# A change to a kernel

A Trainium2 kernel in raw Bass. Each change is traced through the code before it is run; then its result is given, and at the end why.

## The inputs

From the reference program:

~~~python
D_MODEL = 1024
BATCH = 1
SEQ = 256
DEPTH = 2
HEAD_DIM = 64
ROPE_THETA = 10000.0
Q_BLOCK = 128
LN_EPS = 1e-5
NSA_HEADS = 8
NSA_KV_HEADS = 2
NSA_GROUP = NSA_HEADS // NSA_KV_HEADS
CMP_BLOCK = 32
CMP_STRIDE = 16
CMP_HIDDEN = 2 * HEAD_DIM
SLC_BLOCK = 64
SLC_TOPN = 16
WINDOW = 512
FORCE_BONUS = 1.0e4
MOBA_HEADS = 8
MOBA_BLOCK = 256
MOBA_TOPK = 3
MOBA_Q_BLOCK = 32
SB_HEADS = 16
N_GROUPS = 4
EXPERTS_PER_GROUP = 4
N_EXPERTS = N_GROUPS * EXPERTS_PER_GROUP
TOPK_IN_GROUP = 2
EXPERT_HIDDEN = 256
DEEPNORM_ALPHA = float((2 * DEPTH) ** 0.25)
DEEPNORM_BETA = float((8 * DEPTH) ** -0.25)
N_EVEN = (DEPTH + 1) // 2
N_ODD = DEPTH // 2
NSA_Q_W = NSA_HEADS * HEAD_DIM
NSA_KV_W = NSA_KV_HEADS * HEAD_DIM
NSA_GATE_W = 3 * NSA_HEADS
MOBA_W = MOBA_HEADS * HEAD_DIM
EVEN_WIDTHS = (NSA_Q_W, NSA_KV_W, NSA_KV_W, NSA_KV_W, NSA_KV_W, NSA_KV_W, NSA_KV_W,
               NSA_GATE_W, MOBA_W, MOBA_W, MOBA_W)
EVEN_IN_W = sum(EVEN_WIDTHS)
EVEN_OUT_W = NSA_Q_W + MOBA_W
def setup_inputs(seed=0):
    out = dict(first_inputs(seed))
    for name, value in second_inputs(seed + 1).items():
        if name != "x":
            out[name + "_2"] = value
    return out
def setup_inputs(seed=0):
    import zlib
    import numpy as np
    out = dict(_drawn_inputs(seed))
    spreads = {}
    factors = {'nsa_cmp_pos_k': 34.641,
     'nsa_cmp_pos_v': 4.882,
     'moe_b_grp': 5.964,
     'moe_b_rt': 3.05,
     'gla_fwd_gate_b_2': 3.784,
     'gla_norm_w_2': 9.542,
     'router_group_b_2': 19.604,
     'router_expert_b_2': 4.121,
     'final_norm_w_2': 8.102,
     'norm2_w_2': 3.534}
    for name, (base, spread) in spreads.items():
        noise = np.random.default_rng([zlib.crc32(name.encode()), seed]).standard_normal(out[name].shape)
        drawn = base * np.exp(spread * noise) if base else spread * noise
        out[name] = __import__('jax').numpy.asarray(drawn.astype(out[name].dtype))
    for name, factor in factors.items():
        out[name] = (out[name] * factor).astype(out[name].dtype)
    return out
~~~

## The kernel

This version passes the check below. Parts that the changes do not touch are left out, as marked.

~~~python
import itertools
import numpy as np
import concourse.bass as bass
from concourse import mybir
from concourse.alu_op_type import AluOpType as ALU
from contextlib import ExitStack
F32 = mybir.dt.float32
I32 = mybir.dt.int32
ACT = mybir.ActivationFunctionType
AX = mybir.AxisListType.X
P = 128
S = 256
T = S // P
D = 1024
KT = D // P
HD = 64
HALF = HD // 2
CH = 512
# ... lines 19 to 23 left out
RMS_EPS = 1e-6
SCALE = HD ** -0.5
# ... lines 26 to 37 left out
MOE = [(4, 256, 2, 20), (4, 256, 2, 20), (8, 512, 8, 36)]
# ... lines 39 to 42 left out
NMOE = len(MOE)
# ... lines 44 to 144 left out
def root_no(k, t):
    return tile_no(k, t) + (k > 4)
NORM_OF_XT = {1: 0, 2: 1, 3: 2, 4: 4, 5: 5}
def build(nc, a, out):
    ctx = ExitStack()
    with ctx:
        def sb(name, cols, dt=F32):
            return ctx.enter_context(nc.sbuf_tensor(name, [P, cols], dt))
        def sem(name):
            return ctx.enter_context(nc.semaphore(name))
        WEIGHTS = sb("weights", NSLOT * SLOT)
        CONSTS = sb("consts", CONST_W)
        X_ = sb("residual", T * D)
        XT_ = sb("x_transposed", KT * S)
        MIX = sb("mixed", T * D)
        NORM_ = sb("norm_params", 2 * 2 * D)
        PJ = sb("projected", 6208)
        QK = sb("heads_transposed", 14 * S)
        WK = sb("work", 4352)
        SMALL = sb("small_params", 2000)
        MISC = sb("misc", 2200)
# ... lines 166 to 168 left out
        BANKS = ctx.enter_context(nc.psum_tensor("bank", [P, 8 * CH], F32))
        BANK = [BANKS[:, i * CH:(i + 1) * CH] for i in range(8)]
# ... lines 171 to 175 left out
        X = X_[:, :].rearrange("p (t d) -> p t d", t=T)
# ... lines 177 to 179 left out
        NORM = NORM_[:, :].rearrange("p (b w d) -> p b w d", b=2, w=2)
# ... lines 181 to 188 left out
        def misc(n):
            misc_at[0] += n
            assert misc_at[0] <= 2200
            return MISC[:, misc_at[0] - n:misc_at[0]]
# ... lines 193 to 201 left out
        cos1, sin1, angle, turns = (misc(T * HALF) for _ in range(4))
        pos_f = misc(T)
        cmp_posT = misc(2 * NC16).rearrange("p (v c) -> p v c", v=2)
        stats = misc(T * 12).rearrange("p (t w) -> p t w", t=T)
        mean_var = misc(T * 2).rearrange("p (t w) -> p t w", t=T)
        veps, lnv, rstd, newton = (misc(8) for _ in range(4))
        shift = misc(T)
        NO_BIAS = misc(1)
        least = misc(8).rearrange("p (b t) -> p b t", b=4)
        psums = misc(8).rearrange("p (b t) -> p b t", b=4)
        rinv = misc(8).rearrange("p (b t) -> p b t", b=4)
# ... lines 213 to 221 left out
        norm_loaded = [sem("norm0_loaded"), sem("norm1_loaded")]
# ... lines 223 to 260 left out
        var_ready = sem("var_ready")
        rstd_ready = sem("rstd_ready")
        normed = sem("normed")
# ... lines 264 to 274 left out
        scale_ready = sem("scale_ready")
# ... lines 276 to 307 left out
        out_stored = sem("out_stored")
# ... lines 309 to 314 left out
        xc_dve = sem("xc_dve")
        silu_done = sem("silu_done")
        h_ready = sem("h_ready")
        hT_psum = sem("hT_psum")
        hT_ready = sem("hT_ready")
        y_psum = sem("y_psum")
        y1_psum = sem("y1_psum")
        xp_ready = sem("xp_ready")
        gate_w_cleared = sem("gate_w_cleared")
        extra_loaded = [sem("extra0_loaded"), sem("extra1_loaded")]
        extra_psum = sem("extra_psum")
        quarter_free = sem("quarter_free")
        last_quarter = [sem(f"last_quarter{f}") for f in range(4)]
        quarters_loaded = [sem(f"quarters{i}_loaded") for i in range(3)]
# ... lines 329 to 334 stand in the diff
        y1_ready = sem("y1_ready")
        acc_ready = sem("acc_ready")
        acc_half = sem("acc_half")
        GENERAL_SIGNALS = ("loaded", "psum", "act_done", "dve_done")
        general = [{k: sem(f"general{L}_" + k) for k in GENERAL_SIGNALS} for L in range(NMOE)]
        pj = PJ[:, 0:T * W_AB].rearrange("p (t n) -> p t n", t=T)
        qk = QK[:, :].rearrange("p (n s) -> p n s", s=S)
        kv2 = MIX[:, 0:4 * S].rearrange("p (v h s) -> p v h s", v=2, h=2)
        ROPE_TMP = [WK[:, 512 * i:512 * (i + 1)] for i in range(4)]
        SM = [WK[:, 512 * i:512 * (i + 1)] for i in range(2)]
        PR = [WK[:, 1024 + 512 * i:1024 + 512 * (i + 1)] for i in range(3)] + [XT_[:, 1024:1536]]
        PTS = [WK[:, 2560:3072], WK[:, 3072:3584], XT_[:, 0:512], XT_[:, 512:1024]]
        AB_PR = PR[0:3] + [NORM_[:, 3072:3456]]
        AB_PTS = PTS[0:2] + [WK[:, 3584:3968], WK[:, 3968:4352]]
        AB_ROPE_TMP = [NORM_[:, 2048 + 256 * i:2048 + 256 * (i + 1)] for i in range(4)]
        cmp_p_ = misc(2 * P)
        hid_g = misc(2 * 32)
        hid_t = misc(2 * 32)
        hidT = misc(2 * 32).rearrange("p (v n) -> p v n", v=2)
        kcT = misc(NC16)
        vc = misc(P)
        v_blocks = PJ[:, 5680:5680 + 512].rearrange("p (h d) -> p h d", h=8)
        cmp_p = cmp_p_.rearrange("p (t h n) -> p t h n", t=T, h=8)
        cmp_m = misc(16).rearrange("p (t h) -> p t h", t=T)
        cmp_pT_sb = misc(S)
# ... lines 360 to 375 left out
        sbV = PJ[:, 16 * S:16 * S + T * D].rearrange("p (t n) -> p t n", t=T)
# ... lines 377 to 380 left out
        SP_ = [WK[:, BL * (2 + i):BL * (3 + i)] for i in range(3)]
        WL = [WK[:, BL * (5 + i):BL * (6 + i)] for i in range(2)]
        GV, GG, AQ, AK, AV = (PJ[:, 1024 * i:1024 * (i + 1)].rearrange("p (t n) -> p t n", t=T) for i in range(5))
        W5 = PJ[:, 5120:6144]
        gqT, gkT = qk[:, 8:10, :], qk[:, 10:12, :]
        LR = QK[:, 12 * S:13 * S]
        W0, W1, W2, W3 = (WK[:, 1024 * i:1024 * (i + 1)] for i in range(4))
        by_tok = lambda w: w.rearrange("p (r t n) -> p r t n", r=2, t=T)
        by_key = lambda w: w.rearrange("p (r k s) -> p r k s", r=2, k=2)
        gw = GATE_W[:, :].rearrange("p (r n) -> p r n", r=2)
        decay = misc(16).rearrange("p (r k n) -> p r k n", r=2, k=2)
        state = MIX[:, 0:1536].rearrange("p (r k n v) -> p r k n v", r=2, k=2, n=3)
        att = W5.rearrange("p (i s) -> p i s", s=P)
        go_ms = misc(8)
# ... lines 395 to 401 stand in the diff
        XP = PJ[:, XC_COLS:XC_COLS + T * D].rearrange("p (t k c) -> p t k c", t=T, k=KT)
        PB, PW = QK[:, 0:512], QK[:, 512:1024]
        PWT = QK[:, 1024:1536].rearrange("p (a s) -> p a s", a=2)
        SPENT = CONST_W - 5 * CH
        EXTRA_PARTS = [[PJ[:, 4096:6144], QK[:, 1536:3584]],
                       [MIX[:, 0:2048], NORM_[:, 1024:2048], NORM_[:, 3072:4096]],
                       [CONSTS[:, SPENT:CONST_W], GATE_W[:, 0:CH], NORM_[:, 2048:3072]],
                       [XT_[:, 0:2048], X_[:, 0:2048]]]
        def extra_weights(c, n):
            pieces = [part[:, at:at + CH] for part in EXTRA_PARTS[c] for at in range(0, part.shape[1], CH)]
            return pieces[n]
        SUMS = slot(3)[:, 0:T * D].rearrange("p (t d) -> p t d", t=T)
        ZEROS = slot(3)[:, T * D:T * D + CH]
        XP_TILE = slot(4)[:, 0:KT * P].rearrange("p (k s) -> p k s", k=KT)
        WARM_UP = WK[:, 0:P]
        def hidden_rows(L, u):
            at, cols = (2 * CH // 4 * (u % 2), 2 * CH // 4) if L == 2 else (0, CH)
            return HT[:, at:at + cols].rearrange("p (f s) -> p f s", f=4)
        SG, HB = WK[:, 0:512], WK[:, 512:1024]
        HT = WK[:, 1024:1536]
        YS = WK[:, 1536:3584].rearrange("p (a h d) -> p a h d", a=2, h=2)
# ... lines 423 to 430 left out
        group_max, group_sum, max1, max2, tie_sum, gap_exp, weight1, weight2 = (work(T) for _ in range(8))
        place_, weight_by_place_ = (misc(T * 32) for _ in range(2))
        over_f = misc(2)
# ... lines 434 to 443 left out
        def _(sp):
# ... lines 445 to 451 left out
            def load_out(n, w, half):
                free_slot(n)
                if n < N_M0:
                    to = slot(n).rearrange("p (k c) -> p k c", k=KT)
                    cols = slice(half * CH, (half + 1) * CH)
                    for kv in range(2):
                        sp.dma_start(to[HD * kv:HD * kv + HD, 0:4, :], w[kv * S:(kv + 1) * S, cols].rearrange("(j d) c -> d j c", d=HD)
                                     ).then_inc(slot_loaded[n % NSLOT], 16)
                    sp.dma_start(to[:, 4:KT, :], w[2 * S:D, cols].rearrange("(k p) c -> p k c", p=P)).then_inc(slot_loaded[n % NSLOT], 16)
# ... lines 461 to 463 left out
            def load_norm(k, params):
                if k >= 2:
                    sp.wait_ge(normed, tile_no(k - 2, 1))
                for i, v in enumerate(params):
                    sp.dma_start(NORM[:, k % 2, i, :], v.partition_broadcast(P)).then_inc(norm_loaded[k % 2], 16)
# ... lines 469 to 482 left out
            def moe(L):
# ... lines 484 to 491 left out
                def load_in_quarters(i):
# ... lines 493 to 495 left out
                    for q in range(4):
                        cols = slice(q * quarter, (q + 1) * quarter)
                        if q < 3:
                            sp.wait_ge(quarter_free, 3 * i + q + 1)
                        for c in range(2):
# ... lines 501 to 503 left out
                            sp.dma_start(slot(n)[:, cols], expert_source(L, kind, 2 * u + c)[:, cols]
                                         ).then_inc(quarters_loaded[i] if q < 3 else slot_loaded[n % NSLOT], 16)
                def load_extra(c, parts):
                    for p, part in enumerate(EXTRA_PARTS[c]):
                        at, cols = sum(v.shape[1] for v in EXTRA_PARTS[c][:p]), part.shape[1]
                        if p in parts:
                            sp.dma_start(part, expert_source(L, "down", (G - 1) * 2 * units + c)[:, at:at + cols]).then_inc(extra_loaded[c // 2], 16)
                if L == 2:
# ... lines 512 to 520 left out
                    sp.wait_ge(logits_psum, T * NMOE)
                    load_extra(3, (0,))
                    sp.wait_ge(acc_begun, 1)
                    sp.wait_ge(xp_ready, T * NMOE)
# ... lines 525 to 532 left out
                if L == 2:
# ... lines 534 to 536 left out
                    for f in range(4):
                        for c in range(2):
                            n = chunk_no(L, per_group - 2 + c, True)
                            cols = slice(f * D, (f + 1) * D)
                            if f == 0:
                                sp.wait_ge(chunk_done, (G - 1) * per_group + (n - NSLOT + 1))
                            sp.dma_start(slot(n)[:, cols], expert_source(L, "down", G * 2 * units - 2 + c)[:, cols]).then_inc(last_quarter[f], 16)
# ... lines 544 to 557 left out
            for t in range(T):
                sp.dma_start(X[:, t, :], x_src[:, t, :]).then_inc(x_loaded, 16)
# ... lines 560 to 572 left out
            for L in range(NMOE):
# ... lines 574 to 593 left out
            moe(0)
            load_norm(1, (a["ln_ffn_g"][0], a["ln_ffn_b"][0]))
            for n, c in enumerate((4, 0, 2, 1, 3, 5)):
                load_cols(N_SB + n, a["sb_w_in"][0], c * CH, CH)
            load_norm(2, (a["ln_mix_g"][1], a["ln_mix_b"][1]))
            for half in range(2):
                load_out(N_SB + 6 + half, a["sb_w_out"][0], half)
            moe(1)
            load_norm(3, (a["ln_ffn_g"][1], a["ln_ffn_b"][1]))
            load_norm(4, (a["norm1_w_2"][0],))
            for c in range(7):
                load_cols(N_2 + c, a["w_in_2"][0], W2_COL0[c], W2_NCOLS[c])
            for half in range(2):
                load_out(N_2 + 7 + half, a["w_out_2"][0], half)
# ... lines 608 to 616 stand in the diff
            nc.gpsimd.memset(gw[0:2 * RANK, :, :], 0.0).then_inc(gate_w_cleared, 1)
            pool.wait_ge(normed, 10)
            nc.gpsimd.memset(LR[0:2 * RANK + 1, :], 1.0).then_inc(pool_step, 1)
        @block.tensor
        def _(pe):
            mm = nc.tensor.matmul
            def chunk_loaded(n):
                pe.wait_ge(slot_loaded[n % NSLOT], loaded_value(n))
            def by_k(x):
                return x.rearrange("p t (c k) -> p t k c", k=KT)
            def transpose_tile(src, t):
                for kt in range(KT):
                    i = nc.tensor.transpose(BANK[2 * t + kt // 4][:, (kt % 4) * P:(kt % 4 + 1) * P], src[:, t, kt, :], ident)
                    if kt % 4 == 3:
# ... lines 631 to 658 left out
            def project_first(n, seq, k, src, second_at):
                pe.wait_ge(proj_copied, seq - 1)
                pe.wait_ge(normed, tile_no(NORM_OF_XT[k], 0))
# ... lines 662 to 664 left out
                for t in range(T):
                    for kt in range(KT):
                        if t * KT + kt == second_at:
                            pe.wait_ge(normed, tile_no(NORM_OF_XT[k], 1))
# ... lines 669 to 721 left out
            def add_residual(L, t, half):
                pe.wait_ge(normed, tile_no(2 * L, t))
                mm(BANK[4 + 2 * t + half][:, :], const("alpha"), X[:, t, half * CH:(half + 1) * CH], start=False, stop=False)
            def seed_sum(t, half):
                return mm(BANK[4 + 2 * t + half][:, :], ident, X[:, t, half * CH:(half + 1) * CH], start=True, stop=False)
# ... lines 727 to 736 left out
            def out_and_route(L, k, n, kts):
# ... lines 738 to 759 left out
                transpose_tile(by_k(X), 0)
# ... lines 761 to 769 left out
                transpose_tile(by_k(X), 1)
# ... lines 771 to 784 left out
            def first_gather(L, t):
                E, W, cap = MOE[L][0], MOE[L][0] * SLOTS[L], CAP[L]
                WP, rows = E * cap, 2 * SLOTS[L]
                pe.wait_ge(xp_ready, T * L + t + 1)
# ... lines 789 to 799 left out
            def attention(jobs, first, pairs0, extras):
                dil = jobs[0][0] == "dil"
                pr_, pts = (PR, PTS) if dil else (AB_PR, AB_PTS)
                def scores(j):
                    J = first + j
# ... lines 805 to 816 left out
                def transposed(j):
                    J = first + j
# ... lines 819 to 866 left out
            for t in range(T):
                transpose_tile(by_k(X), t)
# ... lines 869 to 979 left out
            def moe(L):
                E, F, _, _ = MOE[L]
# ... lines 982 to 1023 left out
                def group(g, last):
# ... lines 1025 to 1066 left out
                    def down(u, a, half):
# ... lines 1068 to 1081 left out
                        if SPLIT[L]:
                            for f in range(step):
                                for e in range(2):
                                    for c in range(2):
                                        q = 2 * e + c
                                        s0 = n_slots * c + cap * a
                                        col = (e * step + f) * D + half * CH
                                        i = mm(BANK[2 + half][cap * q:cap * (q + 1), :], hT[:, e * step + f, s0:s0 + cap],
                                               slot(n + c)[:, col:col + CH], start=f == 0, stop=f == step - 1)
                        else:
                            for f in range(step):
                                if extra and u == units - 1:
                                    pe.wait_ge(last_quarter[f], 16 * 2)
                                for hh in range(2):
                                    for c in range(2):
                                        r0 = rows * ((u + hh) % 2) + n_slots * c
                                        col = f * D + hh * CH
# ... lines 1099 to 1111 left out
                    def scatter_last(u):
# ... lines 1113 to 1115 left out
                        for t in range(T):
                            for half in range(2):
                                i = mm(BANK[4 + 2 * t + half][:, :], PWT[:, block, t * P:(t + 1) * P], YS[:, block % 2, half, :], start=False, stop=True)
                            i.then_inc(acc_ready, 1)
                    def scatter(u, a, half):
# ... lines 1121 to 1130 left out
                        for t in (a,) if SPLIT[L] else range(T):
                            w = PWT[:, 0, t * P:(t + 1) * P] if SPLIT[L] else PWT[:, block, t * P:(t + 1) * P]
                            i = mm(BANK[4 + 2 * t + half][:, :], w, YS[:, block % 2, half, :], start=L < 2 and begun,
# ... lines 1134 to 1136 left out
                        if half == 1 and final:
                            i.then_inc(acc_ready, 1 if SPLIT[L] else 2)
                        elif half == 1 and last and SPLIT[L]:
                            i.then_inc(acc_ready, 1)
# ... lines 1141 to 1205 left out
                with pe.If(flag > 0):
# ... lines 1207 to 1213 left out
                    with pe.Fori(0, G * 2 * units) as n:
                        with pe.Fori(0, T) as t:
# ... lines 1216 to 1233 left out
                            for half in range(2):
                                for f in range(4):
                                    i = mm(BANKS[:, bass.ds(t * (2 * CH) + (4 + half) * CH, CH)], HT[:, f * P:(f + 1) * P],
                                           slot(2)[:, f * D + half * CH:f * D + (half + 1) * CH], start=False, stop=False)
# ... lines 1238 to 1241 left out
            moe(0)
            keep_clock_up(1, 1)
            project_first(N_SB, 6, 2, by_k(X), KT - 2)
# ... lines 1245 to 1307 left out
            moe(1)
# ... lines 1309 to 1340 left out
            for r in range(2):
                for ns in (((0, 1), (2,)) if r == 0 else ((3, 2), (1,))):
                    for k, n, hh in itertools.product(range(2), ns, range(2)):
                        rows = slice(GCH * (n % 2), GCH * (n % 2) + GCH)
# ... lines 1345 to 1349 left out
            def gla_scores(r, bank):
                for n in range(4):
                    for b in range(2):
                        h, t = b + 2 * (n % 2), n // 2
                        rows = slice(HD * b, HD * b + HD)
# ... lines 1355 to 1364 left out
            for t in range(T):
                for k in range(2):
                    cols = slice(k * P, (k + 1) * P)
                    for hh in range(2):
                        h = 2 * k + hh
                        mm(BANK[2 * t + hh][:, cols], att[:, hh * 4 + t * 2 + k, :], GV[:, t, h * P:(h + 1) * P], start=True, stop=False)
                    for r in range(2):
                        for cc in range(2):
# ... lines 1373 to 1376 left out
                            for hh in range(2):
                                rows = slice(HD * hh, HD * hh + HD)
                                i = mm(BANK[2 * t + hh][GCH * cc:GCH * cc + GCH, cols], qd[rows, r, k, n * GCH:(n + 1) * GCH],
# ... lines 1380 to 1411 left out
            moe(2)
        @block.scalar
        def _(act):
            ac = nc.scalar.activation
            steps = [0]
            def link(i):
                steps[0] += 1
                i.then_inc(act_step, 1)
                act.wait_ge(act_step, steps[0])
# ... lines 1421 to 1434 left out
            def take(seq, n, parts):
                act.wait_ge(chunk_done, n + 1)
                for b, o, rows, ncols, scale in parts:
# ... lines 1438 to 1441 left out
                    i = ac(o, src, ACT.Copy, scale=scale)
                i.then_inc(proj_copied, 1)
            def take_half(n, t, dst, scale, halves):
                if t == 0:
                    act.wait_ge(half_psum, halves)
                    ac(dst, BANK[6][:, :], ACT.Copy, scale=scale).then_inc(half_copied, 1)
                else:
                    act.wait_ge(chunk_done, n + 1)
                    ac(dst, BANK[7][:, :], ACT.Copy, scale=scale).then_inc(proj_copied, 1)
            def rstd_from(k, tiles=range(T)):
                for t in tiles:
                    act.wait_ge(var_ready, root_no(k, t))
                    link(ac(lnv[:, t:t + 1], veps[:, t:t + 1], ACT.Ln))
                    ac(rstd[:, t:t + 1], lnv[:, t:t + 1], ACT.Exp, scale=-0.5).then_inc(rstd_ready, 1)
# ... lines 1456 to 1461 left out
            for c in range(3):
                sc = -SCALE if c == 0 else 1.0
                take(c, c, [(t, pj[:, t, W_COL0[c]:W_COL0[c] + W_NCOLS[c]], P, W_NCOLS[c], sc) for t in range(T)])
                if c == 2:
                    act.wait_ge(proj_copied, 3)
                    ac(pj[:, :, C_GA:C_GA + 24], pj[:, :, C_GA:C_GA + 24], ACT.Exp, scale=-1.0).then_inc(gates_exp, 1)
# ... lines 1468 to 1479 left out
            ac(hid_t, hid_t, ACT.Exp, scale=-2.0 * float(np.sqrt(2.0 / np.pi))).then_inc(hid_exp, 1)
            act.wait_ge(qt_psum, 5)
            ac(qk[:, 5, :], BANK[0][:, 0:S], ACT.Copy).then_inc(qt_act, 1)
            def attention(jobs, first, extras):
                dil = jobs[0][0] == "dil"
                pr, pts = (PR, PTS) if dil else (AB_PR, AB_PTS)
                for s in range(len(jobs) + 3):
                    if s < len(jobs):
                        J = first + s
# ... lines 1489 to 1491 left out
                        for t, (c0, c1) in enumerate(((0, S), (S, 2 * S)) if dil else ((0, P), (P, 3 * P))):
                            i = ac(pr[J % 4][:, c0:c1], SM[J % 2][:, c0:c1], ACT.Exp, scale=-1.0,
                                   bias=least[:, J % 4, t:t + 1], accum_out=psums[:, J % 4, t:t + 1])
# ... lines 1495 to 1497 left out
                    if s >= 3:
                        J = first + s - 3
# ... lines 1500 to 1504 left out
            def cmp_exponent():
                act.wait_ge(cmp_exp_in, 1)
                ac(cmp_p, cmp_p, ACT.Exp, scale=-1.0).then_inc(cmp_exp, 1)
# ... lines 1508 to 1514 left out
            def moe(L, k):
                n = NORM_OF_XT[k]
                def normalised(t):
                    act.wait_ge(scale_ready, T * L + t + 1)
                    ac(XP[:, t, :, :], X[:, t, :].rearrange("p (c k) -> p k c", k=KT), ACT.Identity,
                       scale=rstd[:, t:t + 1], bias=shift[:, t:t + 1]).then_inc(xp_ready, 1)
                def scaled_rows(dst, src, kt):
                    return ac(dst, src, ACT.Identity, scale=feature_g[L][:, kt:kt + 1], bias=feature_b[L][:, kt:kt + 1])
                rstd_from(n, (0,))
                transpose_x(k, lambda: normalised(0))
                rstd_from(n, (1,))
# ... lines 1526 to 1557 left out
                def last_outputs(g, pair):
                    act.wait_ge(chunk_done, g * per_group + (n0 + first_chunk(units, "down", pair * units // pairs) + 2))
                    ac(YS[:, pair % 2, 1, :], BANK[3][:, :], ACT.Copy).then_inc(y1_ready, 1)
                def outputs(g, pair):
                    act.wait_ge(y_psum, g * pairs + (pair0 + pair + 1))
                    r0 = rows * (pair % 2) if rows < P else 0
                    ac(YS[r0:r0 + rows, (pair // 2 if rows < P else pair) % 2, 0, :], BANK[2][r0:r0 + rows, :], ACT.Copy).then_inc(y0_ready, 1)
# ... lines 1565 to 1606 left out
            moe(0, 1)
            rstd_from(1, (0,))
            transpose_x(2, lambda: rstd_from(1, (1,)))
# ... lines 1610 to 1616 left out
            for s in range(16 + 3):
                if s < 16:
# ... lines 1619 to 1622 left out
                    link(ac(AN[s % 2], AN[s % 2], ACT.Exp, scale=-1.0))
                    ac(AN[s % 2], AN[s % 2], ACT.Ln, bias=1.0).then_inc(z_log, 1)
# ... lines 1625 to 1632 left out
            moe(1, 3)
            def two_roots(t):
                rstd_from(3, (t,))
                rstd_from(4, (t,))
# ... lines 1637 to 1643 left out
            ac(W1, W1, ACT.Ln, bias=1.0).then_inc(gz_log, 1)
            take(14, N_2 + 2, [(0, gqT, P, CH, SCALE), (1, gkT, P, CH, 1.0)])
            def take_gla_half(c, t):
                dst, scale = ((GG, 1.0), (AQ, -SCALE), (AK, 1.0), (AV, 1.0))[c - 3]
                take_half(N_2 + c, t, dst[:, t, :], scale, c + 4)
# ... lines 1649 to 1652 left out
            ac(W2, W0, ACT.Exp, scale=-1.0).then_inc(eb_ready, 1)
            for r in range(2):
                for k in range(2):
                    for n in range(4):
                        end = n * GCH + (GCH - 1 if r == 0 else 0)
                        i = ac(by_key(W3)[:, r, k, n * GCH:(n + 1) * GCH], bs[:, r, k, n * GCH:(n + 1) * GCH], ACT.Exp,
                               scale=-1.0, bias=bs[:, r, k, end:end + 1])
# ... lines 1660 to 1666 left out
            for t in range(T):
                i = ac(by_tok2(W3)[:, t, :], GG[:, t, :], ACT.Exp, scale=-1.0)
# ... lines 1669 to 1672 left out
            for t in range(T):
                act.wait_ge(go_psum, t + 1)
                for par in range(2):
                    i = ac(by_tok2(W2)[:, t, :].rearrange("p (hh r v) -> p hh r v", hh=2, r=2)[:, :, par, :],
                           BANK[2 * t + par][:, 0:S].rearrange("p (hh v) -> p hh v", hh=2), ACT.Square)
                i.then_inc(go_square, 1)
            def dil_heads(m):
                for k in range(2):
                    act.wait_ge(qt_psum, 9 + 2 * m + k + 1)
                    ac(qk[:, 4 * m + 2 * k:4 * m + 2 * k + 2, :], BANK[4 + k][:, :].rearrange("p (n s) -> p n s", n=2), ACT.Copy).then_inc(qt_act, 1)
            dil_heads(0)
            act.wait_ge(var_ready, 2 * 5 + 1)
            link(ac(go_l, go_ms, ACT.Ln))
            ac(go_r, go_l, ACT.Exp, scale=-0.5).then_inc(rstd_ready, 1)
            take_gla_half(6, 0)
            dil_heads(1)
            for k in range(2):
                act.wait_ge(goT_psum, k + 1)
                i = ac(mixT[:, 2 * k:2 * k + 2, :], BANK[2 + k][:, :].rearrange("p (n s) -> p n s", n=2), ACT.Copy)
# ... lines 1692 to 1702 stand in the diff
            cp = nc.vector.tensor_copy
            steps = [0]
            def link(i):
                steps[0] += 1
                i.then_inc(dve_step, 1)
                dve.wait_ge(dve_step, steps[0])
            def transpose_x(k):
                dve.wait_ge(xt_psum, 4 * k + 4)
                cp(XT[:, 4:8, P:S], BANK[3][:, :].rearrange("p (k s) -> p k s", k=4)).then_inc(xt_dve, 1)
            def sharpen(r, v, q):
                link(tt(q, r, r, ALU.mult))
# ... lines 1714 to 1719 stand in the diff
                    i = nc.vector.bn_stats(stats[:, t, 6 * half:6 * half + 6], src)
                link(i)
            def ask_rstd(kind, t):
                link(nc.vector.bn_aggr(mean_var[:, t, :], stats[:, t, :]))
                if kind == "layer":
                    ts(veps[:, t:t + 1], mean_var[:, t, 1:2], LN_EPS, None, ALU.add).then_inc(var_ready, 1)
                else:
                    link(tt(newton[:, t:t + 1], mean_var[:, t, 0:1], mean_var[:, t, 0:1], ALU.mult))
                    stt(veps[:, t:t + 1], newton[:, t:t + 1], RMS_EPS, mean_var[:, t, 1:2], ALU.add, ALU.add).then_inc(var_ready, 1)
            def normalise(k, kind, dst, t, from_psum=False):
                dve.wait_ge(norm_loaded[k % 2], NORM_VALUE[k])
                if kind == "layer":
                    for cols in (slice(0, CH), slice(CH, D)) if from_psum else (slice(0, D),):
                        src = BANK[4 + 2 * t + cols.start // CH][:, :] if from_psum else X[:, t, cols]
                        i = stt(X[:, t, cols], src, mean_var[:, t, 0:1], NORM[:, k % 2, 0, cols], ALU.subtract, ALU.mult)
                    link(i)
                dve.wait_ge(rstd_ready, root_no(k, t))
                sharpen(rstd[:, t:t + 1], veps[:, t:t + 1], newton[:, t:t + 1])
                if kind == "layer":
                    stt(dst[:, t, :], X[:, t, :], rstd[:, t:t + 1], NORM[:, k % 2, 1, :], ALU.mult, ALU.add).then_inc(normed, 1)
                else:
                    for cols in (slice(0, CH), slice(CH, D)) if from_psum else (slice(0, D),):
                        src = BANK[4 + 2 * t + cols.start // CH][:, :] if from_psum else X[:, t, cols]
                        to = XP[:, t, :, :].rearrange("p k c -> p c k") if dst is None else dst[:, t, cols]
                        of, w = src, NORM[:, k % 2, 0, cols]
                        if dst is None:
                            of, w = (v.rearrange("p (c k) -> p c k", k=KT) for v in (of, w))
                        i = stt(to, of, rstd[:, t:t + 1], w, ALU.mult, ALU.mult)
                    i.then_inc(normed, 1)
                dve.wait_ge(normed, tile_no(k, t))
            def add_scaled(t, half, alpha, bank):
                c = X[:, t, half * CH:(half + 1) * CH]
                link(stt(c, c, alpha, bank, ALU.mult, ALU.add))
            def first_max(vals, best, eq, tie, t):
                link(nc.vector.reduce_max(best[:, t:t + 1], vals, AX))
                link(stt(eq, vals, best[:, t:t + 1], tie, ALU.is_equal, ALU.mult, accum_out=tie_sum[:, t:t + 1]))
# ... lines 1756 to 1770 left out
            def fold_norm():
                dve.wait_ge(router_psum, 1)
                for L in range(2):
                    NR = MOE[L][3]
                    total = lambda i: BANK[1][:, (2 * L + i) * NR:(2 * L + i + 1) * NR]
                    stt(router_w[L], total(0).unsqueeze(1).to_broadcast([P, KT, NR]), -1.0 / D, router_w[L], ALU.mult, ALU.add)
# ... lines 1777 to 1779 left out
            def add_first_half(L, t, n, alpha):
                dve.wait_ge(*((out_psum, 2 * L + 1) if t == 0 else (chunk_done, n + 1)))
                add_scaled(t, 0, alpha, BANK[6 + t][:, :])
                statistics(t, (0,))
            def add_second_half(L, t, n, alpha, k, kind):
                dve.wait_ge(*((out_psum, 2 * L + 2) if t == 0 else (chunk_done, n + 2)))
                c = X[:, t, CH:D]
                stt(c, c, alpha, BANK[4 + t][:, :], ALU.mult, ALU.add).then_inc(x_raw, 1)
                dve.wait_ge(x_raw, T * L + t + 1)
                statistics(t, (1,))
                ask_rstd(kind, t)
            def scale_of(L, t, k, kind):
                dve.wait_ge(rstd_ready, root_no(k, t))
                sharpen(rstd[:, t:t + 1], veps[:, t:t + 1], newton[:, t:t + 1])
                if kind == "layer":
                    stt(shift[:, t:t + 1], mean_var[:, t, 0:1], -1.0, rstd[:, t:t + 1], ALU.mult, ALU.mult).then_inc(scale_ready, 1)
                else:
                    nc.vector.memset(shift[:, t:t + 1], 0.0).then_inc(scale_ready, 1)
                    nc.vector.memset(NO_BIAS, 0.0).then_inc(normed, 1)
# ... lines 1799 to 1804 left out
            def choose(L, t):
# ... lines 1806 to 1812 left out
                tie_sum_t = tie_sum[:, t:t + 1]
                dve.wait_ge(logits_psum, T * L + t + 1)
                link(stt(lg, BANK[0][:, t * 64:t * 64 + NR], rstd[:, t:t + 1], router_b[L], ALU.mult, ALU.add))
                first_max(lg[:, 0:G], group_max, tile(group_equal, G), tie[:, 0:G], t)
                link(ts(tile(group_other, G), tile(group_equal, G), 2.0, tie_sum_t, ALU.mult, ALU.is_le))
# ... lines 1818 to 1821 left out
                link(stt(equal, masked, max1[:, t:t + 1], tie_e, ALU.is_equal, ALU.mult, accum_out=tie_sum_t))
                link(ts(tile(first_, GE), tile(equal_, GE), 2.0, tie_sum_t, ALU.mult, ALU.is_gt))
                link(stt(tile(masked_, GE), tile(first_, GE), -BIG, tile(masked_, GE), ALU.mult, ALU.add))
                link(nc.vector.reduce_max(max2[:, t:t + 1], tile(masked_, GE), AX))
                link(stt(equal, masked, max2[:, t:t + 1], tie_e, ALU.is_equal, ALU.mult, accum_out=tie_sum_t))
                link(ts(tile(second_, GE), tile(equal_, GE), 2.0, tie_sum_t, ALU.mult, ALU.is_gt))
# ... lines 1828 to 1830 left out
                link(ts(tile(far, GE), tile(chosen_, GE), -4096.0, 4096.0, ALU.mult, ALU.add))
# ... lines 1832 to 1868 left out
            for t in range(T):
                link(ts(cos1[:, t * HALF:(t + 1) * HALF], const("inv_freq"), pos_f[:, t:t + 1], None, ALU.mult))
# ... lines 1871 to 1874 left out
            for i, (o, quarter) in enumerate(((angle, 0.0), (turns, 0.25))):
                n = sin1
                link(ts(n, cos1, 1.0 / TWO_PI, quarter, ALU.mult, ALU.add))
                link(ts(n, n, 12582912.0, None, ALU.add))
                link(ts(n, n, 12582912.0, None, ALU.subtract))
# ... lines 1880 to 1882 left out
                if quarter:
                    link(ts(o, o, TWO_PI * quarter, None, ALU.add))
                ts(o, o, 3.1415925, -3.1415925, ALU.min, ALU.max).then_inc(angle_ready, 1)
# ... lines 1886 to 1900 left out
            link(ts(ga, ga, 1.0, None, ALU.add))
# ... lines 1902 to 1906 left out
            for v, (b, col) in enumerate(((2, S), (3, 0))):
                dve.wait_ge(qt_psum, 3 + v)
                for h in range(2):
                    for half in range(2):
                        n = NC16 - half
                        rows = slice(HD * half, HD * half + HD)
# ... lines 1913 to 1931 left out
            def attention(jobs, first, pairs0, extras):
                dil = jobs[0][0] == "dil"
                pr = PR if dil else AB_PR
                def inverse(j):
                    J = first + j
                    dve.wait_ge(probs_ready, J + 1)
                    if dil:
                        for t in range(T):
                            c = pr[J % 4][:, t * S:(t + 1) * S]
                            i = stt(c, c, 1.0, const("count")[:, t * S:(t + 1) * S], ALU.mult, ALU.mult, accum_out=psums[:, J % 4, t:t + 1])
# ... lines 1942 to 1946 left out
                    for t, (c0, c1) in enumerate(((0, S), (S, 2 * S)) if dil else ((0, P), (P, 3 * P))):
                        c = pr[J % 4][:, c0:c1]
                        if gate is None:
                            i = ts(c, c, rinv[:, J % 4, t:t + 1], None, ALU.mult)
                        else:
                            i = ts(c, c, rinv[:, J % 4, t:t + 1], gate[:, t:t + 1], ALU.mult, ALU.mult)
                    i.then_inc(scaled_ready, 1)
                for s in range(len(jobs) + 5):
                    if s < len(jobs):
                        J = first + s
# ... lines 1957 to 1959 left out
                        for t, (c0, c1) in enumerate(((0, S), (S, 2 * S)) if dil else ((0, P), (P, 3 * P))):
                            i = nc.vector.tensor_tensor_reduce(
                                out=SM[J % 2][:, c0:c1], in0=BANK[J % 2][:, c0:c1],
                                in1=const("unseen" if dil else "causal")[:, c0:c1], scale=1.0, scalar=3e38,
                                op0=ALU.add, op1=ALU.min, accum_out=least[:, J % 4, t:t + 1])
# ... lines 1965 to 1978 left out
            link(ts(hid_t, hid_t, 0.044715, 1.0, ALU.mult, ALU.add))
# ... lines 1980 to 1982 left out
            link(ts(hid_t, hid_t, 1.0, None, ALU.add))
# ... lines 1984 to 2002 left out
            def cmp_softmax_out():
# ... lines 2004 to 2007 left out
                link(ts(cmp_m, cmp_m, 1e-30, None, ALU.max))
# ... lines 2009 to 2016 left out
            mixer_residual(0, N_AB + 7, ALPHA, 0, "layer", 1)
            def moe(L, k, norms):
                E, F, _, NR = MOE[L]
# ... lines 2020 to 2041 left out
                def scaled_rows(dst, src, kt):
                    return ts(dst, src, feature_g[L][:, kt:kt + 1], feature_b[L][:, kt:kt + 1], ALU.mult, ALU.add)
# ... lines 2044 to 2066 left out
                link(ts(weight1, gap_exp, 1.0, None, ALU.add))
# ... lines 2068 to 2079 left out
                def find_overflow():
                    dve.wait_ge(count_psum, L + 1)
                    link(nc.vector.reduce_max(over_f[:, 0:1], COUNT_BANK[L][:, 0:(2 if split else 1) * GE], AX))
                    link(ts(over_f[:, 0:1], over_f[:, 0:1], float(cap), None, ALU.is_gt))
# ... lines 2084 to 2088 left out
                if L < 2:
                    dve.wait_ge(xp_ready, T * (L + 1))
                    dve.wait_ge(norm_loaded[0], NORM_VALUE[2 * L])
                    for t in range(T):
                        link(stt(X[:, t, :], X[:, t, :], mean_var[:, t, 0:1], NORM[:, 0, 0, :], ALU.subtract, ALU.mult))
                        stt(X[:, t, :], X[:, t, :], rstd[:, t:t + 1], NORM[:, 0, 1, :], ALU.mult, ALU.add).then_inc(normed, 1)
# ... lines 2095 to 2102 left out
                def outputs(g, pair, last=False):
# ... lines 2104 to 2111 left out
                    cp(YS[r0:r0 + rows, (pair // 2 if rows < P else pair) % 2, 1, :], BANK[3][from0:from0 + rows, :]).then_inc(y1_ready, 1)
# ... lines 2113 to 2147 left out
                if L < 2:
                    dve.wait_ge(acc_half, L + 1)
                    statistics(0, (0,), from_psum=True)
# ... lines 2151 to 2153 left out
                with dve.If(flag > 0):
                    dve.wait_ge(acc_ready, 2 * L + 2)
# ... lines 2156 to 2159 left out
                    i.then_inc(v["dve_done"], 1)
                    left = left_[:, 0:T * G * E].rearrange("p (t n) -> p t n", t=T)
                    with dve.Fori(0, G * 2 * units) as n:
                        for t in range(T):
                            dve.wait_ge(v["psum"], n * 10 + (5 * t + 4))
                            dve.wait_ge(v["act_done"], n * 6 + (t * 3 + 3))
                            for e in range(per_chunk):
                                c0, c1 = e * F, (e + 1) * F
                                i = stt(HB[:, c0:c1], SG[:, c0:c1], left[:, t, bass.ds(n * per_chunk + e, 1)], BANK[1][:, c0:c1],
                                        ALU.mult, ALU.mult)
                            i.then_inc(v["dve_done"], 1)
                            dve.wait_ge(v["psum"], n * 10 + (5 * t + 5))
                            cp(HT, BANK[2][:, :]).then_inc(v["dve_done"], 1)
                    dve.wait_ge(v["psum"], 10 * G * 2 * units + 2)
# ... lines 2174 to 2193 stand in the diff
                dve.wait_ge(z_psum, h + 1)
                if h >= 4:
                    dve.wait_ge(w_log, h - 3)
                tt(ZM[h % 4], BANK[h % 2][:, 0:BL], const("strict"), ALU.add).then_inc(z_masked, 1)
            def sb_softplus(h):
                dve.wait_ge(z_log, h + 1)
                if h >= 3:
                    dve.wait_ge(r_psum, h - 2)
                stt(SP_[h % 3], ZM[h % 4], 0.0, AN[h % 2], ALU.max, ALU.add).then_inc(sp_ready, 1)
            def sb_weight(h):
                dve.wait_ge(r_psum, h + 1)
                if h >= 2:
                    dve.wait_ge(w_ready, h - 1)
                tt(WL[h % 2], ZM[h % 4], BANK[2 + h % 2][:, 0:BL], ALU.add).then_inc(w_log, 1)
# ... lines 2208 to 2218 left out
            mixer_residual(1, N_SB + 6, ALPHA, 2, "layer", 3)
            def norms_3_and_4(t):
                normalise(3, "layer", X, t, from_psum=True)
                statistics(t, (0, 1))
                ask_rstd("rms", t)
                normalise(4, "rms", U, t)
            moe(1, 3, norms_3_and_4)
# ... lines 2226 to 2241 left out
            link(ts(W2, W0, 0.0, 1.0 / 16, ALU.min, ALU.mult))
# ... lines 2243 to 2259 left out
            dve.wait_ge(normed, 10)
# ... lines 2261 to 2289 left out
            link(ts(W3, W3, 1.0, None, ALU.add))
# ... lines 2291 to 2293 left out
            link(tt(w3h, w3h, gla_norm.unsqueeze(1).to_broadcast([P, 8, P]), ALU.mult))
            dve.wait_ge(go_square, 2)
            link(nc.vector.reduce_sum(go_ms, W2.rearrange("p (i v) -> p i v", v=P), AX))
            link(ts(go_ms, go_ms, 1.0 / P, RMS_EPS, ALU.mult, ALU.add))
            nc.vector.memset(go_n, 0.0).then_inc(var_ready, 1)
            dve.wait_ge(rstd_ready, 2 * 5 + 1)
            dve.wait_ge(var_ready, 2 * 5 + 1)
            sharpen(go_r, go_ms, go_n)
            w0h = W0.rearrange("p (i v) -> p i v", v=P)
            for t in range(T):
                for h in range(4):
                    i = stt(w0h[:, 4 * t + h, :], BANK[2 * t + h % 2][:, (h // 2) * P:(h // 2 + 1) * P], go_r[:, 4 * t + h:4 * t + h + 1],
                            w3h[:, 4 * t + h, :], ALU.mult, ALU.mult)
            i.then_inc(go_ready, 1)
            dve.wait_ge(go_ready, 1)
# ... lines 2309 to 2315 stand in the diff
    return w.rearrange("p (t n) -> p t n", t=T)
_INS = ["x", "positions", "ab_w_in", "ab_w_out", "nsa_cmp_pos_k", "nsa_cmp_pos_v", "nsa_cmp_w1_k", "nsa_cmp_w2_k",
        "nsa_cmp_w1_v", "nsa_cmp_w2_v", "sb_w_in", "sb_w_out", "ln_mix_g", "ln_mix_b", "ln_ffn_g", "ln_ffn_b",
        "moe_w_grp", "moe_b_grp", "moe_w_rt", "moe_b_rt", "moe_w_gate", "moe_w_up", "moe_w_down", "norm1_w_2",
        "w_in_2", "gla_fwd_gate_w_2", "gla_fwd_gate_b_2", "gla_bwd_gate_w_2", "gla_bwd_gate_b_2",
        "gla_norm_w_2", "w_out_2", "norm2_w_2", "router_group_w_2", "router_group_b_2", "router_expert_w_2",
        "router_expert_b_2", "expert_w_gate_2", "expert_w_up_2", "expert_w_down_2", "final_norm_w_2"]
def _launchable(nc, inputs):
    arrays, a = {}, {}
    for name in _INS:
        v = np.ascontiguousarray(inputs[name])
        arrays[f"in_{name}_dram"] = v
        a[name] = nc.dram_tensor(f"in_{name}_dram", v.shape, mybir.dt.from_np(v.dtype), kind="ExternalInput").ap()
    table = np.ascontiguousarray(np.concatenate([CONST[k] for k in CONST], 1))
    arrays["constants_dram"] = table
    a["constants"] = nc.dram_tensor("constants_dram", table.shape, F32, kind="ExternalInput").ap()
    out = nc.dram_tensor("out_dram", (1, S, D), F32, kind="ExternalOutput").ap()
# ... lines 2333 to 2341 left out
~~~

## The check

Each version is built for the chip and then run in the instruction-level simulator with its race detector on. The run must end, and the outputs must be finite and agree with the reference within bounds. A version can fail by a data race, a semaphore race, a deadlock, NaN or inf, wrong values, a read of memory that it has not written, or a refusal by the build. The simulator fills memory that was never written with NaN and refuses most reads of bytes that still belong to an earlier tile.

## Change 1, to the kernel above

~~~diff
--- before.py
+++ after.py
@@ -329,6 +329,7 @@
         part_psum = sem("part_psum")
         part_ready = sem("part_ready")
         square_ready = sem("square_ready")
+        half_weighted = sem("half_weighted")
         half_psum = sem("half_psum")
         half_copied = sem("half_copied")
         y0_ready = sem("y0_ready")
@@ -395,7 +396,7 @@
         go_r = misc(8)
         go_l = misc(8)
         go_n = misc(8)
-        final_ms = misc(2)
+        final_ms = misc(4)
         XC_COLS = max(KT * m[0] * n for m, n in zip(MOE, SLOTS))
         xcT = PJ[:, 0:XC_COLS]
         XT_KEPT = xcT[:, 0:KT * P].rearrange("p (k s) -> p k s", k=KT)
@@ -608,9 +609,10 @@
             moe(2)
             load_norm(6, (a["final_norm_w_2"],))
             o = out[0].rearrange("(t p) d -> p t d", p=P)
-            for t in range(T):
-                sp.wait_ge(normed, 12 + t + 1)
-                sp.dma_start(o[:, t, :], X[:, t, :]).then_inc(out_stored, 16)
+            sp.wait_ge(xp_ready, T * NMOE + 1)
+            sp.dma_start(o[:, 0, :], X[:, 0, :]).then_inc(out_stored, 16)
+            sp.wait_ge(normed, 12 + 1)
+            sp.dma_start(o[:, 1, :], X[:, 1, :]).then_inc(out_stored, 16)
             sp.wait_ge(out_stored, 16 * T)
         @block.gpsimd
         def _(pool):
@@ -1692,11 +1694,16 @@
             i.then_inc(goT_ready, 1)
             attention(DIL_JOBS, len(AB_JOBS), {1: lambda: take_gla_half(6, 1)})
             moe(2, 5)
-            act.wait_ge(acc_ready, 6)
-            for half in range(2):
-                i = ac(YS[:, 0, half, :], BANK[6 + half][:, :], ACT.Square, accum_out=final_ms[:, half:half + 1])
-            i.then_inc(square_ready, 1)
-            rstd_from(6)
+            for t in range(T):
+                act.wait_ge(acc_ready, 4 + t + 1)
+                for half in range(2):
+                    if half:
+                        act.wait_ge(half_weighted, t + 1)
+                    ac(YS[:, 0, half, :], BANK[4 + 2 * t + half][:, :], ACT.Square,
+                       accum_out=final_ms[:, 2 * t + half:2 * t + half + 1]).then_inc(square_ready, 1)
+                rstd_from(6, (t,))
+            act.wait_ge(scale_ready, T * NMOE + 1)
+            ac(X[:, 0, :], X[:, 0, :], ACT.Identity, scale=rstd[:, 0:1], bias=shift[:, 0:1]).then_inc(xp_ready, 1)
         @block.vector
         def _(dve):
             tt, ts, stt = nc.vector.tensor_tensor, nc.vector.tensor_scalar, nc.vector.scalar_tensor_tensor
@@ -1714,6 +1721,28 @@
                 link(tt(q, q, v, ALU.mult))
                 link(ts(q, q, -0.5, 1.5, ALU.mult, ALU.add))
                 link(tt(r, r, q, ALU.mult))
+            def final_norm():
+                def weighted(t):
+                    dve.wait_ge(acc_ready, 4 + t + 1)
+                    tt(X[:, t, CH:D], BANK[5 + 2 * t][:, :], NORM[:, 0, 0, CH:D], ALU.mult).then_inc(half_weighted, 1)
+                    dve.wait_ge(square_ready, 2 * t + 1)
+                    link(tt(X[:, t, 0:CH], BANK[4 + 2 * t][:, :], NORM[:, 0, 0, 0:CH], ALU.mult))
+                def mean_square(t):
+                    dve.wait_ge(square_ready, 2 * t + 2)
+                    link(tt(newton[:, t:t + 1], final_ms[:, 2 * t:2 * t + 1], final_ms[:, 2 * t + 1:2 * t + 2], ALU.add))
+                    ts(veps[:, t:t + 1], newton[:, t:t + 1], 1.0 / D, RMS_EPS, ALU.mult, ALU.add).then_inc(var_ready, 1)
+                def root(t):
+                    dve.wait_ge(rstd_ready, root_no(6, t))
+                    sharpen(rstd[:, t:t + 1], veps[:, t:t + 1], newton[:, t:t + 1])
+                dve.wait_ge(norm_loaded[0], NORM_VALUE[6])
+                weighted(0)
+                mean_square(0)
+                weighted(1)
+                root(0)
+                nc.vector.memset(tie_sum, 0.0).then_inc(scale_ready, 1)
+                mean_square(1)
+                root(1)
+                ts(X[:, 1, :], X[:, 1, :], rstd[:, 1:2], None, ALU.mult).then_inc(normed, 1)
             def statistics(t, halves, from_psum=False):
                 for half in halves:
                     src = BANK[4 + 2 * t + half][:, :] if from_psum else X[:, t, half * CH:(half + 1) * CH]
@@ -2174,20 +2203,14 @@
                     if L < 2:
                         nc.vector.bn_stats(stats[:, 0, 0:6], BANK[4][:, :]).then_inc(v["dve_done"], 1)
                         dve.wait_ge(v["dve_done"], 4 * G * 2 * units + 2)
+                if L == 2:
+                    final_norm()
+                    return
                 for t in range(T):
                     dve.wait_ge(acc_ready, 2 * L + t + 1)
-                    if L < 2 or t == 0:
-                        statistics(t, (0, 1) if L == 2 or t else (1,), from_psum=True)
-                        ask_rstd("rms" if L == 2 else "layer", t)
-                    else:
-                        dve.wait_ge(square_ready, 1)
-                        link(tt(newton[:, t:t + 1], final_ms[:, 0:1], final_ms[:, 1:2], ALU.add))
-                        ts(veps[:, t:t + 1], newton[:, t:t + 1], 1.0 / D, RMS_EPS, ALU.mult, ALU.add).then_inc(var_ready, 1)
-                    if L < 2:
-                        norms(t)
-                if L == 2:
-                    for t in range(T):
-                        norms(t)
+                    statistics(t, (0, 1) if t else (1,), from_psum=True)
+                    ask_rstd("layer", t)
+                    norms(t)
             moe(0, 1, lambda t: normalise(1, "layer", X, t, from_psum=True))
             transpose_x(2)
             def sb_mask(h):
@@ -2309,7 +2332,7 @@
             dve.wait_ge(goT_ready, 1)
             attention(DIL_JOBS, len(AB_JOBS), 8, {})
             mixer_residual(2, N_2 + 7, 1.0, 5, "rms", 5)
-            moe(2, 5, lambda t: normalise(6, "rms", X, t, from_psum=True))
+            moe(2, 5, None)
 SMALL_TOTAL = 16 * (NMOE * (1 + G + 2) + 4 + 1 + 5)
 NORM_VALUE = {0: 32, 1: 32, 2: 64, 3: 64, 4: 80, 6: 96}
 def by_tok2(w):
~~~

### Trace

1. The hunks, in order.
 - New semaphore `half_weighted`.
 - `final_ms` grows from `misc(2)` to `misc(4)`.
 - sync: the store of `X[:, 0, :]` waits on `xp_ready` 7, the store of `X[:, 1, :]` on `normed` 13.
 - scalar: for each t, squares of BANK[4+2t] and BANK[5+2t] into `YS[:, 0, half, :]`, `square_ready` +1 each, `rstd_from(6, (t,))`; then tile 0 is scaled in place.
 - vector: new `final_norm`, with `X`, `NORM[:, 0, 0, :]`, `newton`, `veps`, `rstd`, `tie_sum`.
 - vector `moe`: L == 2 calls `final_norm()` and returns; L < 2 keeps statistics, `ask_rstd("layer", t)` and `norms(t)`.
 - The last call passes `None` for `norms`.

2. Allocation and Python. `final_ms` adds 2 fp32 columns to `misc`, whose limit is `assert misc_at[0] <= 2200`; the growth is 8 bytes per partition. One more semaphore is small against the 256 on the core, of which some are reserved. The only printed uses of `norms` are the loop now reached for L < 2 alone, so `None` is not called there. For L < 2 the new loop reduces to the old branches: t=0 takes `(1,)`, t=1 takes `(0, 1)`, then `norms(t)`. Old L < 2 with t=1 took the else branch: its guard was `L < 2 or t == 0`, so it took the statistics branch instead. That matches.

3. Counts. `var_ready`: norms 0 to 4 give 10, the `go_n` memset gives 11, norm 5 gives 12 and 13. `root_no(6, 0)` is 13+1 = 14 and `root_no(6, 1)` is 15; `mean_square(0)` and `mean_square(1)` raise exactly those. `rstd_ready` runs the same way. `scale_ready`: 2 per layer gives 6, the `tie_sum` memset is 7 = `T * NMOE + 1`. `xp_ready`: `normalised` gives 6, the final Identity 7. `normed`: 12 after norm 5 (its two increments are on the `NO_BIAS` memsets), and the last `ts` gives 13, which sync awaits. Nothing printed awaits 14 any more. `out_stored` still reaches 32.

4. Can the two engines deadlock? Vector: `norm_loaded[0]` 96, `acc_ready` 5, writes BANK[5] times weight, `half_weighted` 1, then waits for `square_ready` 1. Scalar: `acc_ready` 5, squares BANK[4], raising 1, then waits for `half_weighted` 1, already issued; squares BANK[5], raising 2. Vector `mean_square(0)` needs 2 and raises `var_ready` 14; scalar makes the root. Vector `weighted(1)` raises `half_weighted` 2 and waits for 3, which scalar raises after its root. Scalar waits for `half_weighted` 2, raises 4, then waits for 15. Vector runs `root(0)`, the memset, `mean_square(1)`, giving 15, then `root(1)` after `rstd_ready` 15. Scalar ends on `scale_ready` 7, raised earlier. Every wait is fed by something issued before it. The norm load waits on `normed` 10, reached much earlier, so it does not depend on this section.

5. Bank collisions: the Trainium skill has any two of TensorE, ScalarE and VectorE on one bank and quadrant as an error. At t=0 scalar reads bank 4 while vector reads bank 5; they swap through `square_ready` 1 and `half_weighted` 1. TensorE may then be writing banks 6 and 7 for t=1, which are other banks. At t=1, both wait for `acc_ready` 6, take 6 and 7, and swap through 3 and 2. Vector moving on to bank 6 while scalar is still at bank 4 is excluded, and would be harmless. The swap is closed in both directions.

6. Does the earlier scalar write to `YS[:, 0, ...]` hit a scatter still running? The old wait was 6; now it is 5, when t=1 matmuls of `scatter_last` still read `YS[:, block % 2, half, :]`. For L = 2, E = 8 and F = 512: a down chunk holds 4 f pieces of D columns, so one expert fills a chunk and units = 4. `hidden_rows` gives 64 positions per unit, so rows = 64 and two units share a block. `outputs` stores pair 3 at `(3 // 2) % 2` = 1, and `PWT` has a = 2. The last scatter, of unit 3, therefore reads `YS[:, 1, ...]`; the scalar writes plane 0. The lines setting `block` are left out, but `outputs` fixes where its data lies. Plane 0 was read by earlier matmuls, and matmuls complete in program order by the skill, so `acc_ready` 5 covers them.

7. Does `weighted(0)` write `X[:, 0, :]` too early? `EXTRA_PARTS[3]` uses `X_[:, 0:2048]` for down weights of extra chunk c = 3, i.e. unit 1 of the last group. Its matmuls precede the last scatter in the PE stream, so they are complete at `acc_ready` 5. The seed reads of `X` come earlier still. `NORM[:, 0, 0, :]` is columns 0 to 1023, and the extra parts use 1024 upwards, so no weights overlie the final norm weight.

8. Same-engine ordering. Is `X[:, 1, CH:D]`, never linked, visible to the last `ts`? Vector waits for `square_ready` 4, and scalar raised that after `half_weighted` 2, which completes that write. The lower half is linked. For tile 0, scalar itself waited for `half_weighted` 1, and the lower half was linked before `scale_ready` 7. `rstd[:, 0:1]` ends with a link in `sharpen`. The scalar's rewrite of `YS[:, 0, 0, :]` at t=1 follows `var_ready` 14, which followed `square_ready` 2.

9. `newton[:, t]` is linked before `ts` reads it; `sharpen` overwrites it after `rstd_ready`, which depends on that `ts`. Columns for t=0 and t=1 are disjoint. `shift[:, 0:1]` holds 0 from the rms branch of `scale_of`, so Identity gives x·w·rstd. `tie_sum` was last touched by linked vector steps in `choose`; its storage line is left out, but TensorE is past its last matmul by then.

10. Legality: each `tt` has one PSUM and one SBUF input; Square reads PSUM with fp32 accumulation in SBUF; Identity with column scale and bias is an existing form. The overflow branch's scalar tail is left out; both versions have scalar read accumulation banks just after it.

11. Nothing traced fails. The riskiest new access is the write to `YS[:, 0, ...]` at `acc_ready` 5; the index `(pair // 2 if rows < P else pair) % 2` closes it. The forecast is a pass, with the residual doubt on left-out block and overflow lines.

Verdict before the run: it passes the check (chance of passing: 86 in 100).

### Result

The version passed the check. It also gave the right result on a Trainium2 chip.

## Why change 1 passed

A near version failed with a data race:

~~~text
PsumBankConflict: PSUM bank conflict (core 0): Activation READ(bank) and the earlier DVE READ(bank) both use PSUM bank 4, partitions 0-31, and nothing orders them: the earlier instruction is DVE instruction #929 and engine Activation is only synchronized with DVE instructions through #928.
Prior Instruction I-7742 : DVE TensorTensor wait:S[acc_ready]>=5 out=[dt.float32@residual_set:[[2048, 128], [1, 512]]] in=[dt.float32@bank_set+2048:[[4096, 128], [1, 512]], dt.float32@norm_params_set:[[4096, 128], [1, 512]]] op=AluOpType.mult 
[cut]
~~~

From that version to this one:

~~~diff
--- before.py
+++ after.py
@@ -330,4 +330,5 @@
         part_ready = sem("part_ready")
         square_ready = sem("square_ready")
+        half_weighted = sem("half_weighted")
         half_psum = sem("half_psum")
         half_copied = sem("half_copied")
@@ -1697,6 +1698,8 @@
                 act.wait_ge(acc_ready, 4 + t + 1)
                 for half in range(2):
-                    i = ac(YS[:, 0, half, :], BANK[4 + 2 * t + half][:, :], ACT.Square, accum_out=final_ms[:, 2 * t + half:2 * t + half + 1])
-                i.then_inc(square_ready, 1)
+                    if half:
+                        act.wait_ge(half_weighted, t + 1)
+                    ac(YS[:, 0, half, :], BANK[4 + 2 * t + half][:, :], ACT.Square,
+                       accum_out=final_ms[:, 2 * t + half:2 * t + half + 1]).then_inc(square_ready, 1)
                 rstd_from(6, (t,))
             act.wait_ge(scale_ready, T * NMOE + 1)
@@ -1722,10 +1725,9 @@
                 def weighted(t):
                     dve.wait_ge(acc_ready, 4 + t + 1)
-                    for half in range(2):
-                        cols = slice(half * CH, (half + 1) * CH)
-                        i = tt(X[:, t, cols], BANK[4 + 2 * t + half][:, :], NORM[:, 0, 0, cols], ALU.mult)
-                    link(i)
+                    tt(X[:, t, CH:D], BANK[5 + 2 * t][:, :], NORM[:, 0, 0, CH:D], ALU.mult).then_inc(half_weighted, 1)
+                    dve.wait_ge(square_ready, 2 * t + 1)
+                    link(tt(X[:, t, 0:CH], BANK[4 + 2 * t][:, :], NORM[:, 0, 0, 0:CH], ALU.mult))
                 def mean_square(t):
-                    dve.wait_ge(square_ready, t + 1)
+                    dve.wait_ge(square_ready, 2 * t + 2)
                     link(tt(newton[:, t:t + 1], final_ms[:, 2 * t:2 * t + 1], final_ms[:, 2 * t + 1:2 * t + 2], ALU.add))
                     ts(veps[:, t:t + 1], newton[:, t:t + 1], 1.0 / D, RMS_EPS, ALU.mult, ALU.add).then_inc(var_ready, 1)
~~~

The easiest place to break is the pair of engines that both start on `acc_ready` 5 and both must read PSUM banks 4 and 5. The deciding rule, that two engines may not use one bank and quadrant at once even when both only read, stands in the Trainium skill's PSUM page. The simulator's message reports a breach of it.

In this version each engine takes a different bank. Vector reads BANK[5] and raises `half_weighted`; scalar squares BANK[4] and raises `square_ready`. Scalar passes `act.wait_ge(half_weighted, t + 1)` before bank 5, and vector passes `dve.wait_ge(square_ready, 2 * t + 1)` before bank 4. At t=1 the same swap covers banks 6 and 7 with values 2 and 3.

The near version had neither wait. Both loops began at half 0 after the same `acc_ready` value. Its message names the Activation read and DVE #929, a TensorTensor with `wait:S[acc_ready]>=5` writing `residual_set`, on bank 4. That is the first `tt` of its `weighted(0)`, and scalar was synchronized with DVE only through #928.

The swap cannot deadlock: vector raises `half_weighted` before it waits, and scalar squares the first bank before it waits. The simulator pass and the chip result are both reported.

The trace in hindsight. Step 5 decided it: it matched the opposite bank orders to the two waits, and step 4 showed that neither wait blocks the other. The near version's message shows that this place does fail without the waits; step 11 had named the write to `YS[:, 0, ...]` as the riskiest access instead.

These three statements are false. Step 2 says "Old L < 2 with t=1 took the else branch"; the old guard `L < 2 or t == 0` is true there, so the statistics branch ran, as the same step then says. The conclusion that L < 2 is unchanged stands. Step 9 says of `tie_sum` that "its storage line is left out"; the line `group_max, group_sum, max1, max2, tie_sum, ... = (work(T) for _ in range(8))` is printed, and only the definition of `work` is left out. Step 10 says "each `tt` has one PSUM and one SBUF input"; that holds for the two in `weighted`, while the `tt` in `mean_square` and those in `sharpen` read SBUF alone. None has two PSUM inputs, so the conclusion on legality stands.

Step 6 rested on left-out lines that set `block`; step 9 on the left-out call of `scale_of` and definition of `work`; step 10 on the left-out overflow branch. The result settles these doubts for the path that was run. Whether the overflow branch ran is not shown.

To carry over. When a change makes ScalarE and VectorE both read the same PSUM banks after one TensorE signal, check on each bank for a wait that puts one engine after the other (in each direction where they swap banks, as here), since two reads also collide.
